# Two gated-linear and differential attention layers, feed-forward blocks and a mixer

A Trainium2 kernel in raw Bass, and a series of changes to it. Each change is traced through the code, then its result is given.

The sync engine loads weight chunks in pairs into raw[0] and raw[1], and the Pool engine splits each into a rounded part wh[u] and a remainder wl[u], counting w_ready. The tensor engine multiplies high and low parts of weights and activations, three products for each pair, into PSUM banks 2u and 2u + 1, while banks 4 to 7 serve attention, the gated linear recurrence and the norms. The scalar and vector engines drain these banks, apply exponentials, gates and norms, and add each block's result into x. All order between engines is by counted semaphores: tile_done and half_used let weights be refilled, banks_free lets banks be rewritten, and counts such as gla_copied and m_prod guard smaller buffers.

## The inputs

The reference program's inputs, by name, type and shape:

~~~text
x: float32 [1, 512, 1024]
c: float32 [1, 1024]
w_ada: float32 [2, 1024, 3072]
b_ada: float32 [2, 3072]
norm_g: float32 [2, 1024]
w_in: float32 [2, 1024, 3600]
conv_w: float32 [2, 4, 1024]
w_gk: float32 [2, 16, 256]
b_gk: float32 [2, 256]
gla_norm_g: float32 [2, 128]
qn_g: float32 [2, 64]
kn_g: float32 [2, 64]
lam_q1: float32 [2, 64]
lam_k1: float32 [2, 64]
lam_q2: float32 [2, 64]
lam_k2: float32 [2, 64]
diff_norm_g: float32 [2, 128]
w_out: float32 [2, 1024, 1024]
ffn1_norm_2: float32 [1, 1024]
ffn1_w_in_2: float32 [1, 1024, 5632]
ffn1_w_out_2: float32 [1, 2816, 1024]
mix_norm_2: float32 [1, 1024]
w_in_2: float32 [1, 1024, 7168]
sgu_norm_2: float32 [1, 1024]
sgu_w_2: float32 [1, 8, 128, 128]
sgu_b_2: float32 [1, 8, 128]
conv_w_2: float32 [1, 3, 1024]
w_proj_a_2: float32 [1, 1024, 1024]
w_proj_b_2: float32 [1, 1024, 1024]
w_out_2: float32 [1, 1024, 1024]
ffn2_norm_2: float32 [1, 1024]
ffn2_w_in_2: float32 [1, 1024, 5632]
ffn2_w_out_2: float32 [1, 2816, 1024]
final_norm_2: float32 [1024]
~~~

## The kernel

This version passes the check below. Parts that the changes do not touch are left out, as marked.

~~~python
import math
from contextlib import ExitStack
import numpy as np
import concourse.bass as bass
import concourse.mybir as mybir
F32 = mybir.dt.float32
F32R = mybir.dt.float32r
ALU = mybir.AluOpType
ACT = mybir.ActivationFunctionType
AX_X = mybir.AxisListType.X
P = 128
D = 1024
S = 512
KT = D // P
TB = S // P
EPS = 1e-6
LAYERS = 2
CHUNK = 64
NCH = S // CHUNK
HEADS = 4
DK = 64
RANK = 16
CONV_K = 4
GLA_QK = 256
WIDTH = 512
D_FF = 2816
FT = D_FF // P
FH = FT // 2
CW = 16 * P
FW = FH * P
NEG = -1.0e30
L_Q, L_K, L_V, L_CONV, L_Z, L_OUT = 2, 2, 2, 4, 4, 4
L_UNITS = L_Q + L_K + L_V + L_CONV + L_Z + L_OUT
M_V, M_U, M_CX, M_GB, M_MERGE, M_OUT = 4, 4, 8, 4, 16, 4
M_UNITS = M_V + M_U + M_CX + M_GB + M_MERGE + M_OUT
FFN_UNITS = FT + KT
FFN_CHUNKS = FT + 2 * KT
# ... lines 38 to 43 left out
STEPS = HEADS * TB
def lam_init(l):
    return 0.8 - 0.6 * math.exp(-0.3 * l)
def build(nc, ins, out):
    ctx = ExitStack()
    with ctx:
        def sem(name):
            return ctx.enter_context(nc.semaphore(name))
# ... lines 52 to 55 left out
        def at(name, shape, dt, offset):
            n = 4 * int(np.prod(shape[1:]))
            assert offset + n <= top, (name, offset + n, top)
            return nc.alloc_sbuf_tensor_at(name, shape, dt, offset=offset, align_bytes=4)
        def sb(name, shape, dt=F32):
            n = (4 * int(np.prod(shape[1:])) + 31) // 32 * 32
            t = at(name, shape, dt, cursor[0])
            cursor[0] += n
            return t
        ps = ctx.enter_context(nc.psum_tensor("ps", [P, 8, 512], F32))
# ... lines 66 to 104 left out
        def place(name, shape, dt=F32):
            n = (4 * int(np.prod(shape[1:])) + 31) // 32 * 32
            t = at(name, shape, dt, cursor[0])
            cursor[0] += n
            return t
# ... lines 110 to 116 left out
        at_k = cursor[0]
        k_tok = place("k_tok", [P, TB, WIDTH])
        kf = place("kf", [P, HEADS, S])
        v = place("v", [P, TB, WIDTH])
        zg = place("zg", [P, TB, 2 * WIDTH])
        at_p = cursor[0]
        prob = place("prob", [P, 2, 2, S])
        attn_t = place("attn_t", [P, 2, S])
        o_diff = place("o_diff", [P, TB, WIDTH])
        ss_qk = place("ss_qk", [P, 2, TB, 8])
        r_qk = place("r_qk", [P, 2, TB, 8])
        nrq = place("nrq", [P, TB, 8])
        smax = place("smax", [P, 2, 2])
        nbias = place("nbias", [P, 2, 2])
        zs = place("zs", [P, 2, 2])
        rz = place("rz", [P, 2, 2])
        ss_o = place("ss_o", [P, TB, 8])
        sd_o = place("sd_o", [P, TB, 8])
        r_o = place("r_o", [P, TB, 8])
        aend = place("aend", [P, 2, NCH])
        k_sq = at("k_sq", [P, TB, WIDTH], F32, at_p)
        states = at("states", [P, NCH, 2, 256], F32, arena)
        log_a = at("log_a", [P, TB, 256], F32, at_k)
        decay = at("decay", [P, TB, 256], F32, at_k + 4096)
        gv = at("gv", [P, TB, WIDTH], F32, at_p)
        soft = at("soft", [P, TB, 256], F32, at_p + 8192)
        wr_h = at("wr_h", [P, KT, P], F32R, at_p + 4096)
        o_gla = at("o_gla", [P, TB, WIDTH], F32, at_conv + 4 * S * 4)
        o = (o_gla, o_diff)
        wr_l = at("wr_l", [P, KT, P], F32R, at_p)
        cursor[0] = arena
# ... lines 148 to 280 left out
        N_SMALL = 16 * (len(small) + 3 + LAYERS)
        ADA_N = LAYERS * KT * 2
# ... lines 283 to 285 left out
            def load_pair(dram, size, i, chunk):
                for u in range(2):
                    if not (isinstance(i, int) and chunk == 0):
                        sp.wait_ge(w_ready, i * 2 + (chunk + u - 1))
                    sp.dma_start(raw[u][:, 0:size], dram[i * 2 + u]).then_inc(raw_landed[u], 16)
# ... lines 291 to 304 left out
        def _(pool):
            nc.gpsimd.memset(ones[:], 1.0).then_inc(pool_step, 1)
            nc.gpsimd.memset(ident[:], 0.0).then_inc(pool_step, 1)
            nc.gpsimd.memset(later[:], 1.0 / 16).then_inc(pool_step, 1)
            nc.gpsimd.memset(glr[:], 1.0).then_inc(pool_step, 1)
            pool.wait_ge(pool_step, 4)
            nc.gpsimd.affine_select(out=ident[:], in_=ident[:], compare_op=ALU.not_equal, fill=1.0, base=0,
                                    pattern=[[-1, P]], channel_multiplier=1).then_inc(pool_step, 1)
            nc.gpsimd.affine_select(out=later[:], in_=later[:], compare_op=ALU.is_gt, fill=0.0, base=0,
                                    pattern=[[-1, P]], channel_multiplier=1).then_inc(pool_step, 1)
            def split(size, i, chunk, unit, u):
                pool.wait_ge(raw_landed[u], i * 16 + (8 * chunk + 16))
                if size == CW:
                    if not (isinstance(i, int) and chunk == 0):
                        pool.wait_ge(tile_done, i * 4 + (2 * unit + 2 * u - 2))
                elif u == 0:
                    pool.wait_ge(half_used, i + (0 if unit < UNIT0["mixer"] else KT))
                else:
                    pool.wait_ge(tile_done, i * 2 + 2 * unit)
                pool.sem_inc(pool_saw, 1)
                nc.gpsimd.tensor_copy(wh[u][:, 0:size], raw[u][:, 0:size]).then_inc(w_high, 1)
                pool.wait_ge(w_high, i * 2 + (chunk + u + 1))
                nc.gpsimd.tensor_tensor(wl[u][:, 0:size], raw[u][:, 0:size], wh[u][:, 0:size].bitcast(F32),
                                        ALU.subtract).then_inc(w_ready, 1)
            chunk = 0
            for dram, count, size, unit, halves in segments:
                first = 0
                if chunk == 0:
                    split(size, 0, 0, 0, 0)
                    split(size, 0, 0, 0, 1)
                    first = 1
                else:
                    pool.wait_ge(tile_done, 2 * unit - 2)
                    if halves:
                        pool.wait_ge(half_used, halves)
                with pool.Fori(first, count // 2) as i:
                    for u in range(2):
                        split(size, i, chunk, unit, u)
                chunk += count
        N_CONST = 10
        @block.scalar
        def _(act):
            for dst, src in small:
                act.dma_start(dst[:], src).then_inc(small_in, 16)
            act.dma_start(lam_in[:], ins["lam"].to_broadcast([P, LAYERS * 4 * DK])
                          .rearrange("p (l a d) -> p l a d", l=LAYERS, a=4)).then_inc(small_in, 16)
            act.dma_start(o_g[:], ins["o_g"].to_broadcast([P, LAYERS * 2 * P])
# ... lines 352 to 356 left out
            def link(ins_):
                chain[0] += 1
                ins_.then_inc(act_step, 1)
                act.wait_ge(act_step, chain[0])
            def copied(unit):
                for u in range(2):
                    act.wait_ge(banks_free[u], unit + 4)
            def ada_load(n):
                l, k, half = n // (2 * KT), n // 2 % KT, n % 2
                if n >= 4:
                    act.wait_ge(ada_used, n - 3)
                act.dma_start(ada_w[n % 4][:], ins["w_ada"][l, k, :, half * 1536:half * 1536 + 1536]
                              ).then_inc(ada_landed[n % 4], 16)
            for n in range(4):
# ... lines 371 to 377 left out
            def squares(n, ms=range(KT)):
                for m in ms:
                    at_ = n * KT + m
                    if n == 0:
                        act.wait_ge(x_in, 16)
                    else:
                        act.wait_ge(x_ready, at_ - KT + 1)
                    if at_ >= 2:
                        act.wait_ge(sq_used, at_ - 1)
                    nc.scalar.activation(sq[:, m % 2], x[:, m], ACT.Square).then_inc(sq_ready, 1)
            def norm(n, splits=True):
                act.wait_ge(norm_ss, n + 1)
                nc.scalar.activation(norm_sd[:], ps[:, 6, 0:TB], ACT.Sqrt, bias=eps[:, 0:1],
                                     scale=1.0 / D).then_inc(norm_root, 1)
                if splits:
                    for k in range(KT):
                        high(f"norm{n}", k, xh[:, k])
            def high(name, k, dst):
                at_ = SPLIT0[name] + k
                act.wait_ge(tmp_ready, at_ + 1)
                nc.scalar.activation(dst, tmp[:, k % 2], ACT.Copy).then_inc(high_ready, 1)
            act.wait_ge(consts, N_CONST)
            for l in range(LAYERS):
                name = f"layer{l}"
# ... lines 402 to 411 left out
                for dst in (k_tok, v):
                    for u in range(2):
                        for t in range(2):
                            act.wait_ge(tile_done, 2 * unit + 2 * u + t + 1)
                            nc.scalar.activation(dst[:, 2 * t:2 * t + 2, 256 * u:256 * u + 256],
                                                 ps[:, 2 * u + t].rearrange("p (b c) -> p b c", b=2),
                                                 ACT.Copy).then_inc(banks_free[u], 1)
                    copied(unit)
                    act.sem_inc(qk_copied, 1)
                    unit += 2
                act.wait_ge(glr_done, l + 1)
                nc.scalar.activation(glr[0:RANK], ps[0:RANK, 4], ACT.Copy).then_inc(glr_copied, 1)
                act.wait_ge(qk_var, l + 1)
                nc.scalar.activation(r_qk[:], ss_qk[:], ACT.Sqrt, bias=eps[:, 0:1], scale=1.0 / DK
                                     ).then_inc(qk_root, 1)
                with act.Fori(0, L_CONV // 2) as i:
                    for u in range(2):
                        for t in range(2):
                            act.wait_ge(tile_done, i * 4 + (2 * unit + 2 * u + t + 1))
                            nc.scalar.activation(
                                u_in[:, bass.ds(i * 4 + (2 * u + t), 1), CONV_K - 1:], ps[:, 2 * u + t:2 * u + t + 1],
                                ACT.Copy).then_inc(banks_free[u], 1)
                            act.wait_ge(banks_free[u], i * 2 + (2 * (unit // 2) + t + 3))
                            act.sem_inc(conv_in, 1)
# ... lines 436 to 450 left out
                for h in range(HEADS):
                    act.wait_ge(k_turned, l * HEADS + h + 1)
                    nc.scalar.activation(kf[:, h], ps[:, 4 + h], ACT.Copy).then_inc(kf_ready, 1)
                def exps(s):
                    qb, h = s // HEADS, s % HEADS
                    n = P * (qb + 1)
                    if s >= 2:
                        act.wait_ge(attn_turned, l * STEPS + s - 1)
                    act.wait_ge(bias_ready, l * STEPS + s + 1)
                    for m in range(2):
                        nc.scalar.activation(prob[:, s % 2, m, 0:n], ps[:, 4 + m, 0:n], ACT.Exp,
                                             bias=nbias[:, s % 2, m:m + 1],
                                             scale=r_qk[:, 1, qb, 2 * h + m:2 * h + m + 1],
                                             accum_out=zs[:, s % 2, m:m + 1]).then_inc(exp_done, 1)
                def copy_turned(s):
                    n = P * (s // HEADS + 1)
                    act.wait_ge(attn_turned, l * STEPS + s + 1)
                    if s >= 2:
                        act.wait_ge(pv_done, l * STEPS + s - 1)
                    nc.scalar.activation(attn_t[:, s % 2, 0:n], ps[:, 6, 0:n], ACT.Copy
                                         ).then_inc(at_copied, 1)
                def copy_o(s):
                    qb, h = s // HEADS, s % HEADS
                    act.wait_ge(pv_done, l * STEPS + s + 1)
                    nc.scalar.activation(o_diff[:, qb, h * P:h * P + P], ps[:, 7, 0:P],
                                         ACT.Copy).then_inc(o_copied, 1)
                for s in range(STEPS + 2):
                    if s < STEPS:
# ... lines 479 to 486 left out
                link(nc.scalar.activation(soft[:], soft[:], ACT.Exp, scale=-1.0))
                nc.scalar.activation(soft[:], soft[:], ACT.Ln, bias=eps[:, 2:3]).then_inc(gate_soft, 1)
                act.wait_ge(decay_mm, 2 * l + 1)
                nc.scalar.activation(decay[:], ps[:, 6:8].rearrange("p a (b c) -> p (a b) c", b=2),
                                     ACT.Exp).then_inc(decay_exp, 1)
                act.wait_ge(decay_mm, 2 * l + 2)
                nc.scalar.activation(aend[:], ps[:, 4, 0:16].rearrange("p (a c) -> p a c", a=2),
                                     ACT.Exp).then_inc(decay_exp, 1)
                for tb in range(TB):
                    act.wait_ge(gv_turned, l * TB + tb + 1)
                    nc.scalar.activation(gv[:, tb], ps[:, 4 + tb % 2], ACT.Copy).then_inc(gv_ready, 1)
                for tb in range(TB):
                    act.wait_ge(gla_o, l * TB + tb + 1)
                    nc.scalar.activation(o_gla[:, tb].rearrange("p (a b c) -> p a b c", a=2, b=2),
                                         ps[:, 6:8, 0:256].rearrange("p b (a c) -> p a b c", a=2),
                                         ACT.Copy).then_inc(gla_copied, 1)
                act.wait_ge(o_var, l + 1)
                nc.scalar.activation(sd_o[:, :, 0:4], ss_o[:, :, 0:4], ACT.Sqrt, bias=eps[:, 1:2],
                                     scale=1.0 / P).then_inc(o_root, 1)
                nc.scalar.activation(sd_o[:, :, 4:8], ss_o[:, :, 4:8], ACT.Sqrt, bias=eps[:, 0:1],
                                     scale=1.0 / P).then_inc(o_root, 1)
                for j in range(2 * TB):
                    g, tb = j // TB, j % TB
                    act.wait_ge(o_turned, l * 8 + j + 1)
                    nc.scalar.activation(xh[:, 4 * g:4 * g + 4, tb * P:tb * P + P],
                                         ps[:, 4 + j % 4].rearrange("p (h c) -> p h c", h=4),
                                         ACT.Copy).then_inc(mix_high, 1)
                squares(l + 1)
            def ffn(name, n):
                norm(n)
                unit = UNIT0[name]
                split = SPLIT0[name]
                with act.Fori(0, FT // 2) as i:
                    for u in range(2):
# ... lines 521 to 523 left out
                        act.wait_ge(tmp_ready, i * 2 + (split + u + 1))
                        nc.scalar.activation(fh[:, bass.ds(i * 2 + u, 1)], tmp[:, u:u + 1], ACT.Copy
                                             ).then_inc(high_ready, 1)
                squares(n + 1)
            ffn("ffn1", 2)
            norm(3)
            unit = UNIT0["mixer"]
            for j in range(M_V):
                for t in range(2):
# ... lines 533 to 536 left out
            copied(unit + 2)
            act.sem_inc(m_v, 1)
            act.dma_start(ws_t[:], ins["sgu_w_t"]).then_inc(sgu_in, 16)
            act.dma_start(bs[:].rearrange("p h q -> p (h q)"), ins["sgu_b"].to_broadcast([P, KT * P])
# ... lines 541 to 546 left out
                        nc.scalar.activation(u2[:, bass.ds(i * 4 + (2 * u + t), 1)],
                                             ps[:, 2 * u + t:2 * u + t + 1],
                                             ACT.Gelu_apprx_tanh).then_inc(banks_free[u], 1)
            copied(unit + 2)
            act.sem_inc(m_u, 1)
            unit += M_U
            act.wait_ge(m_root_in, 1)
            nc.scalar.activation(ss_v[:, 1], ss_v[:, 0], ACT.Sqrt, bias=eps[:, 0:1], scale=1.0 / D
                                 ).then_inc(m_root, 1)
            with act.Fori(0, M_CX // 2) as i:
                for u in range(2):
                    act.wait_ge(tile_done, i * 4 + (2 * unit + 2 * u + 1))
                    act.wait_ge(m_prod, i * 2 + u)
                    nc.scalar.activation(gc[:, u], ps[:, 2 * u], ACT.Copy).then_inc(m_gc, 1)
            unit += M_CX
            for h in range(KT):
                high("sgu", h, ah[:, h])
            for m in range(KT):
                high("gb", m, bh[:, m])
            unit += M_GB
            for j in range(KT):
                for t in range(2):
                    act.wait_ge(tile_done, 2 * unit + 4 * j + t + 1)
                    if j:
                        act.wait_ge(m_sig_used, 2 * j)
                    nc.scalar.activation(gc[:, t], ps[:, t], ACT.Sigmoid).then_inc(m_sig, 1)
                act.wait_ge(m_sig, 2 * j + 2)
                act.sem_inc(banks_free[0], 2)
                high("merge", j, mh[:, j])
            squares(4)
# ... lines 577 to 579 left out
        def _(pe):
            def products(bank_ap, wt, xk, first, last):
                (w0, w1), (x0, x1) = wt, xk
                nc.tensor.matmul(bank_ap, w0, x0, start=first, stop=False)
                nc.tensor.matmul(bank_ap, w0, x1, start=False, stop=False)
                return nc.tensor.matmul(bank_ap, w1, x0, start=False, stop=last)
            def claim(i, unit, u):
                pe.wait_ge(banks_free[u], i * 2 + (unit + 2))
            def chunk_ready(i, chunk, u):
                pe.wait_ge(w_ready, i * 2 + (chunk + u + 1))
            def feature_unit(i, unit, chunk, u, moving):
                claim(i, unit, u)
                chunk_ready(i, chunk, u)
                for t in range(2):
                    mh_, ml_ = moving[t]
                    for k in range(KT):
                        cols = slice((t * KT + k) * P, (t * KT + k + 1) * P)
                        last = products(ps[:, 2 * u + t], (wh[u][:, cols], wl[u][:, cols]),
                                        (mh_[:, k], ml_[:, k]), k == 0, k == KT - 1)
                    last.then_inc(tile_done, 1)
            def token_unit(i, unit, chunk, u):
                claim(i, unit, u)
                chunk_ready(i, chunk, u)
                for tb in range(TB):
                    cols = slice(tb * P, tb * P + P)
                    dst = ps[:, 2 * u + tb // 2, (tb % 2) * 256:(tb % 2) * 256 + 256]
                    for k in range(KT):
                        w = slice(k * 256, k * 256 + 256)
                        nc.tensor.matmul(dst, xh[:, k, cols], wh[u][:, w], start=(k == 0), stop=False)
                        nc.tensor.matmul(dst, xl[:, k, cols], wh[u][:, w], start=False, stop=False)
# ... lines 610 to 613 left out
            def units(count, unit, chunk, body):
                with pe.Fori(0, count // 2) as i:
                    for u in range(2):
                        body(i, unit, chunk, u)
            both_x = [(xh, xl), (xh, xl)]
            def norm(n):
                pe.wait_ge(sumsq_ready, n + 1)
                for tb in range(TB):
                    last = nc.tensor.matmul(ps[:, 6, tb:tb + 1], sumsq[:, tb * P:tb * P + P], ones[:, 0:1],
                                            start=True, stop=True)
                last.then_inc(norm_ss, 1)
                pe.wait_ge(diag_ready, n + 1)
                nc.tensor.matmul(ps[:, 7], ones[:], sq[:, 1], start=True,
                                 stop=True).then_inc(norm_bc, 1)
            pe.wait_ge(consts, N_CONST)
            for l in range(LAYERS):
                pe.wait_ge(ada_sum, l + 1)
                for m in range(24):
                    last = nc.tensor.matmul(ps[:, 4, m:m + 1], acc[:, m * P:m * P + P], ones[:, 0:1],
                                            start=True, stop=True)
                last.then_inc(ada_cols, 1)
            for l in range(LAYERS):
                name = f"layer{l}"
                unit, chunk = UNIT0[name], CHUNK0[name]
                norm(l)
                pe.wait_ge(low_ready, SPLIT0[f"norm{l}"] + KT)
                units(L_Q, unit, chunk, lambda i, a, b, u: feature_unit(i, a, b, u, both_x))
                unit += L_Q
# ... lines 642 to 650 left out
                for h in range(HEADS):
                    pe.wait_ge(q_sq, l * HEADS + h + 1)
                    for tb in range(TB):
                        last = nc.tensor.matmul(ps[:, 5, tb * 8 + 2 * h:tb * 8 + 2 * h + 2],
                                                sq[:, h % 2, tb * P:tb * P + P], inhalf[:],
                                                start=True, stop=True)
                    last.then_inc(q_ss, 1)
# ... lines 658 to 670 left out
                def score(s):
                    qb, h = s // HEADS, s % HEADS
                    if s:
                        pe.wait_ge(exp_done, 2 * (l * STEPS + s))
                    for m in range(2):
                        rows = slice(64 * m, 64 * m + 64)
                        nc.tensor.matmul(ps[:, 4 + m, 0:P * (qb + 1)], q[rows, h, qb * P:qb * P + P],
                                         kf[rows, h, 0:P * (qb + 1)], start=True, stop=True
                                         ).then_inc(scores, 1)
                def turn(s):
                    pe.wait_ge(attn_ready, l * STEPS + s + 1)
                    if s:
                        pe.wait_ge(at_copied, l * STEPS + s)
                    for kb in range(s // HEADS + 1):
                        last = nc.tensor.transpose(ps[:, 6, kb * P:kb * P + P],
                                                   prob[:, s % 2, 0, kb * P:kb * P + P], ident[:])
                    last.then_inc(attn_turned, 1)
                def pv(s):
                    qb, h = s // HEADS, s % HEADS
                    pe.wait_ge(at_copied, l * STEPS + s + 1)
                    if s:
                        pe.wait_ge(o_copied, l * STEPS + s)
                    for kb in range(qb + 1):
                        last = nc.tensor.matmul(ps[:, 7, 0:P], attn_t[:, s % 2, kb * P:kb * P + P],
                                                v[:, kb, h * P:h * P + P], start=(kb == 0), stop=(kb == qb))
                    last.then_inc(pv_done, 1)
# ... lines 697 to 714 left out
                for tb in range(TB):
                    for p in range(2):
                        last = nc.tensor.matmul(ps[:, 4, p * NCH + 2 * tb:p * NCH + 2 * tb + 2],
                                                log_a[:, tb, p * P:p * P + P], inchunk[:], start=True,
                                                stop=True)
                last.then_inc(decay_mm, 1)
# ... lines 721 to 737 left out
                def outer(c):
                    if c >= 2:
                        pe.wait_ge(state_ready, l * NCH + c - 1)
                    rows = slice(64 * (c % 2), 64 * (c % 2) + 64)
                    for p in range(2):
                        last = nc.tensor.matmul(ps[:, 4 + c % 2, p * 256:p * 256 + 256],
                                                decay[rows, c // 2, p * P:p * P + P],
                                                gv[rows, c // 2, p * 256:p * 256 + 256],
                                                start=True, stop=True)
                    last.then_inc(outer_done, 1)
                def read_out(tb):
                    pe.wait_ge(state_ready, l * NCH + 2 * tb + 2)
                    if tb:
                        pe.wait_ge(gla_copied, l * TB + tb)
                    for half in range(2):
                        c = 2 * tb + half
                        for h in range(HEADS):
                            rows = slice(64 * (h % 2), 64 * (h % 2) + 64)
                            last = nc.tensor.matmul(
                                ps[64 * half:64 * half + 64, 6 + h % 2, (h // 2) * P:(h // 2) * P + P],
                                conv[rows, h // 2, c * CHUNK:(c + 1) * CHUNK],
                                states[rows, c, h // 2, (h % 2) * P:(h % 2) * P + P],
                                start=True, stop=True)
                    last.then_inc(gla_o, 1)
                for c in range(NCH):
                    outer(c)
                    if c >= 3 and c % 2:
                        read_out(c // 2 - 1)
                read_out(TB - 1)
                pe.wait_ge(gla_copied, (l + 1) * TB)
                for j in range(2 * TB):
                    g, tb = j // TB, j % TB
# ... lines 770 to 778 left out
            def ffn(name, n):
                norm(n)
                pe.wait_ge(low_ready, SPLIT0[f"norm{n}"] + KT)
                unit, chunk = UNIT0[name], CHUNK0[name]
                units(FT, unit, chunk, lambda i, a, b, u: feature_unit(i, a, b, u, both_x))
                unit += FT
                chunk += FT
                pe.wait_ge(low_ready, SPLIT0[name] + FT)
                with pe.Fori(0, KT // 2) as i:
                    for m in range(2):
                        claim(i, unit, m)
                        for half in range(2):
                            pe.wait_ge(w_ready, i * 4 + (chunk + 2 * m + half + 1))
                            for kk in range(FH):
                                k = half * FH + kk
# ... lines 794 to 796 left out
                            if half == 0:
                                last.then_inc(half_used, 1)
                        last.then_inc(tile_done, 2)
            ffn("ffn1", 2)
# ... lines 801 to 831 left out
        def _(dve):
            chain = [0]
            def link(ins_):
                chain[0] = chain[0] + 1
                ins_.then_inc(dve_step, 1)
                dve.wait_ge(dve_step, chain[0])
            def low(name, k, dst, hi):
                at_ = SPLIT0[name] + k
                dve.wait_ge(high_ready, at_ + 1)
                nc.vector.tensor_tensor(dst, tmp[:, k % 2], hi.bitcast(F32), ALU.subtract).then_inc(low_ready, 1)
            def tmp_free(name, k):
                at_ = SPLIT0[name] + k
                if at_ >= 2:
                    dve.wait_ge(low_ready, at_ - 1)
            def add_square(n, m):
                at_ = n * KT + m
                dve.wait_ge(sq_ready, at_ + 1)
                if m == 0:
                    ins_ = nc.vector.tensor_copy(sumsq[:], sq[:, 0])
                else:
                    dve.wait_ge(sq_used, at_)
                    ins_ = nc.vector.tensor_tensor(sumsq[:], sumsq[:], sq[:, m % 2], ALU.add)
                ins_.then_inc(sq_used, 1)
                if m == KT - 1:
                    dve.wait_ge(sq_used, at_ + 1)
                    dve.sem_inc(sumsq_ready, 1)
            def norm(n, gain, shift=None):
# ... lines 859 to 864 left out
                for k in range(KT):
# ... lines 866 to 872 left out
                    if shift is None:
                        nc.vector.scalar_tensor_tensor(out=tmp[:, k % 2], in0=x[:, k],
                                                       scalar=gain[:, k:k + 1], in1=ps[:, 7],
                                                       op0=ALU.mult, op1=ALU.mult).then_inc(tmp_ready, 1)
                    else:
                        link(nc.vector.tensor_tensor(tmp[:, k % 2], x[:, k], ps[:, 7], ALU.mult))
                        nc.vector.tensor_scalar(tmp[:, k % 2], tmp[:, k % 2], gain[:, k:k + 1],
# ... lines 880 to 884 left out
            def residual(n, unit, scale_of, whole_unit):
                for m in range(KT):
                    j, t = (m, 0) if whole_unit else (m // 2, m % 2)
                    u = j % 2
                    dve.wait_ge(tile_done, 2 * (unit + j) + (2 if whole_unit else t + 1))
                    nc.vector.scalar_tensor_tensor(out=x[:, m], in0=ps[:, 2 * u + t], scalar=scale_of(m),
                                                   in1=x[:, m], op0=ALU.mult, op1=ALU.add
                                                   ).then_inc(x_ready, 1)
                    dve.wait_ge(x_ready, (n - 1) * KT + m + 1)
                    dve.sem_inc(banks_free[u], 2 if whole_unit else 1)
                    if m:
                        add_square(n, m - 1)
                add_square(n, KT - 1)
            for u in range(2):
                dve.sem_inc(banks_free[u], 2)
            nc.vector.memset(inchunk[:], 0.0).then_inc(consts, 1)
            nc.vector.memset(inhalf[:], 0.0).then_inc(consts, 1)
            dve.wait_ge(consts, 2)
            for h in range(2):
                rows = slice(h * 64, h * 64 + 64)
                nc.vector.memset(inchunk[rows, h:h + 1], 1.0 / 16).then_inc(consts, 1)
                nc.vector.memset(inhalf[rows, h:h + 1], 1.0).then_inc(consts, 1)
            for i, value in enumerate((EPS, 64 * EPS, 1.0)):
                nc.vector.memset(eps[:, i:i + 1], value).then_inc(consts, 1)
            dve.wait_ge(pool_step, 6)
            nc.vector.memset(later[64:128, 0:64], 0.0).then_inc(consts, 1)
            dve.wait_ge(small_in, N_SMALL)
            nc.vector.tensor_tensor(qkg[:], qk_g[:, :, 0], qk_g[:, :, 1], ALU.mult).then_inc(dve_step, 1)
            nc.vector.tensor_tensor(lam_p[:], lam_in[:, :, 0:4:2], lam_in[:, :, 1:4:2], ALU.mult
                                    ).then_inc(dve_step, 1)
            dve.wait_ge(dve_step, 2)
            chain[0] = 2
            link(nc.vector.tensor_scalar(qkg[:], qkg[:], DK ** -0.5, None, ALU.mult))
            nc.vector.tensor_reduce(lam_s[:], lam_p[:], AX_X, ALU.add).then_inc(lam_ready, 1)
            for l in range(LAYERS):
                link(nc.vector.tensor_scalar(o_g[:, l, 1], o_g[:, l, 1], 1.0 - lam_init(l), None, ALU.mult))
            dve.wait_ge(c_ready, 1)
            for l in range(LAYERS):
                if l:
                    dve.wait_ge(ada_cols, l)
                for k in range(KT):
                    for half in range(2):
                        n = (l * KT + k) * 2 + half
                        cols = slice(half * 1536, half * 1536 + 1536)
                        dve.wait_ge(ada_landed[n % 4], 16 * (n // 4 + 1))
                        if k == 0:
                            ins_ = nc.vector.tensor_scalar(acc[:, cols], ada_w[n % 4][:], c_act[:, 0:1], None,
                                                           ALU.mult)
                        else:
                            dve.wait_ge(ada_used, n - 1)
                            ins_ = nc.vector.scalar_tensor_tensor(
# ... lines 936 to 938 left out
                dve.wait_ge(ada_used, (l + 1) * 2 * KT)
                dve.sem_inc(ada_sum, 1)
                dve.wait_ge(ada_cols, l + 1)
                link(nc.vector.tensor_tensor(mod[:, l], ps[:, 4, 0:24], b_ada[:, l], ALU.add))
# ... lines 943 to 945 left out
            for l in range(LAYERS):
                link(nc.vector.scalar_tensor_tensor(out=neglam[:, l:l + 1], in0=lam_e[:, l, 1:2],
                                                    scalar=-lam_init(l), in1=lam_e[:, l, 0:1],
                                                    op0=ALU.add, op1=ALU.subtract))
            dve.wait_ge(consts, N_CONST)
            for m in range(KT):
                add_square(0, m)
            for l in range(LAYERS):
# ... lines 954 to 1003 left out
                        o_g[:, l].unsqueeze(2).to_broadcast([P, 2, HEADS, P]), ALU.mult
                    ).then_inc(dve_step, 1)
                chain[0] += TB
                def biases(s):
                    qb, h = s // HEADS, s % HEADS
                    n = P * (qb + 1)
                    dve.wait_ge(scores, 2 * (l * STEPS + s) + 2)
                    for m in range(2):
                        ins_ = nc.vector.memset(ps[0:64, 4 + m, n - 64:n], NEG)
                        ins_.then_inc(dve_step, 1)
                        chain[0] += 1
                    dve.wait_ge(dve_step, chain[0])
                    link(nc.vector.tensor_reduce(smax[:, s % 2], ps[:, 4:6, 0:n], AX_X, ALU.max))
                    nc.vector.tensor_tensor(nbias[:, s % 2], smax[:, s % 2], nrq[:, qb, 2 * h:2 * h + 2], ALU.mult
                                            ).then_inc(bias_ready, 1)
                def combine(s):
                    n = P * (s // HEADS + 1)
                    dve.wait_ge(exp_done, 2 * (l * STEPS + s) + 2)
                    link(nc.vector.reciprocal(rz[:, s % 2], zs[:, s % 2]))
                    link(nc.vector.tensor_scalar(prob[:, s % 2, 1, 0:n], prob[:, s % 2, 1, 0:n], rz[:, s % 2, 1:2],
                                                 neglam[:, l:l + 1], ALU.mult, ALU.mult))
                    nc.vector.scalar_tensor_tensor(out=prob[:, s % 2, 0, 0:n], in0=prob[:, s % 2, 0, 0:n],
                                                   scalar=rz[:, s % 2, 0:1], in1=prob[:, s % 2, 1, 0:n],
                                                   op0=ALU.mult, op1=ALU.add).then_inc(attn_ready, 1)
                for s in range(STEPS + 1):
                    if s < STEPS:
                        biases(s)
                    if s:
                        combine(s - 1)
                dve.wait_ge(gate_mm, l + 1)
                nc.vector.tensor_scalar(log_a[:], ps[:, 4:6].rearrange("p a (b c) -> p (a b) c", b=2), 0.0,
                                        None, ALU.min).then_inc(gate_min, 1)
                dve.wait_ge(gate_soft, l + 1)
                nc.vector.tensor_tensor(log_a[:], log_a[:], soft[:], ALU.subtract).then_inc(loga_ready, 1)
                dve.wait_ge(gk_turned, l + 1)
                nc.vector.tensor_tensor(decay[:], ps[:, 6:8].rearrange("p a (b c) -> p (a b) c", b=2),
                                        decay[:], ALU.mult).then_inc(gk_ready, 1)
                for c in range(NCH):
                    dve.wait_ge(outer_done, l * NCH + c + 1)
                    for p in range(2):
                        if c == 0:
                            ins_ = nc.vector.tensor_copy(states[:, 0, p], ps[:, 4, p * 256:p * 256 + 256])
                        else:
                            if p == 0:
                                dve.wait_ge(state_ready, l * NCH + c)
# ... lines 1049 to 1054 left out
                dve.wait_ge(o_copied, (l + 1) * STEPS)
                dve.wait_ge(gla_copied, (l + 1) * TB)
                dve.wait_ge(gla_o, (l + 1) * TB)
                for g in range(2):
# ... lines 1059 to 1069 left out
                def mix_lows(j):
                    g, tb = j // TB, j % TB
                    dve.wait_ge(mix_high, l * 8 + j + 1)
                    hi = xh[:, 4 * g:4 * g + 4, tb * P:tb * P + P]
                    nc.vector.tensor_tensor(xl[:, 4 * g:4 * g + 4, tb * P:tb * P + P],
                                            ps[:, 4 + j % 4].rearrange("p (h c) -> p h c", h=4),
                                            hi.bitcast(F32), ALU.subtract).then_inc(mix_low, 1)
# ... lines 1077 to 1087 left out
            def ffn(name, n, gain):
                norm(n, gain)
                unit, split = UNIT0[name], SPLIT0[name]
                gate0 = 0 if name == "ffn1" else FT
                with dve.Fori(0, FT // 2) as i:
                    for u in range(2):
# ... lines 1094 to 1098 left out
                        dve.wait_ge(tmp_ready, i * 2 + (split + u + 1))
                        dve.sem_inc(banks_free[u], 2)
                        dve.wait_ge(high_ready, i * 2 + (split + u + 1))
                        nc.vector.tensor_tensor(fl[:, bass.ds(i * 2 + u, 1)], tmp[:, u:u + 1],
                                                fh[:, bass.ds(i * 2 + u, 1)].bitcast(F32), ALU.subtract
                                                ).then_inc(low_ready, 1)
                residual(n + 1, unit + FT, lambda m: 0.5, True)
            ffn("ffn1", 2, gains[:, 0])
            norm(3, gains[:, 1])
            unit = UNIT0["mixer"]
            nc.vector.memset(tpad[:], 0.0).then_inc(dve_step, 1)
            chain[0] += 1
            dve.wait_ge(dve_step, chain[0])
            dve.sem_inc(m_prod, 1)
            dve.wait_ge(m_v, 1)
            for tb in range(TB):
                link(nc.vector.tensor_tensor(v2_sq[:], v2[:, tb], v2[:, tb], ALU.mult))
                link(nc.vector.tensor_reduce(ss_v[:, 0, tb:tb + 1], v2_sq[:], AX_X, ALU.add))
            dve.sem_inc(m_root_in, 1)
            dve.wait_ge(m_root, 1)
            link(nc.vector.reciprocal(ss_v[:, 2], ss_v[:, 1]))
            for tb in range(TB):
                link(nc.vector.tensor_scalar(v2[:, tb], v2[:, tb], ss_v[:, 2, tb:tb + 1], None, ALU.mult))
            dve.sem_inc(m_vn, 1)
            unit += M_V + M_U
            for j in range(M_CX):
# ... lines 1125 to 1127 left out
                link(nc.vector.tensor_tensor(tpad[:, u, 1:S + 1], ps[:, 2 * u + 1], gc[:, u], ALU.mult))
                dve.sem_inc(banks_free[u], 2)
                dve.sem_inc(m_prod, 1)
                link(nc.vector.tensor_scalar(cv[:, j], tpad[:, u, 0:S], conv2_w[:, j, 0:1], None, ALU.mult))
                for tap in (1, 2):
# ... lines 1133 to 1175 left out
def _tiles(w):
    return w.reshape(-1, P, w.shape[-1]).transpose(1, 0, 2)
def _feature_chunks(a, b):
    n = a.shape[1] // P
    both = np.stack([_tiles(a).reshape(P, KT, n, P), _tiles(b).reshape(P, KT, n, P)])
    return both.transpose(3, 1, 0, 2, 4).reshape(n, P, CW)
def _pair_chunks(w):
    n = w.shape[1] // P
    t = _tiles(w).reshape(P, KT, n // 2, 2, P)
    return t.transpose(2, 0, 3, 1, 4).reshape(n // 2, P, CW)
def _token_chunks(w):
    n = w.shape[1] // 256
    return _tiles(w).reshape(P, KT, n, 256).transpose(2, 0, 1, 3).reshape(n, P, CW)
def _half_chunks(w):
    t = w.reshape(2, FH, P, KT, P)
    return t.transpose(3, 0, 2, 1, 4).reshape(2 * KT, P, FW)
def _columns(a):
    a = a.reshape(*a.shape[:-1], -1, P)
    return np.moveaxis(a, -1, 0)
def kernel(x, c, w_ada, b_ada, norm_g, w_in, conv_w, w_gk, b_gk, gla_norm_g, qn_g, kn_g, lam_q1, lam_k1,
# ... lines 1196 to 1240 left out
    ins = {name: nc.dram_tensor(name, a.shape, F32, kind="ExternalInput").ap() for name, a in arrays.items()}
    out = nc.dram_tensor("y_t", (P, KT, S), F32, kind="ExternalOutput").ap()
# ... lines 1243 to 1246 left out
~~~

## The check

Each version is built for the chip and then run in the instruction-level simulator with its race detector on. The run must end, and the outputs must be finite and agree with the reference within bounds. A version can fail by a data race (a PSUM bank conflict among them), a semaphore race, a deadlock, NaN or inf, wrong values, a read of memory that it has not written, or a refusal by the build. The simulator fills memory that was never written with NaN and refuses most reads of bytes that still belong to an earlier tile.

## Change 1, to the kernel above

~~~diff
--- before.py
+++ after.py
@@ -318,7 +318,7 @@
                     if not (isinstance(i, int) and chunk == 0):
                         pool.wait_ge(tile_done, i * 4 + (2 * unit + 2 * u - 2))
                 elif u == 0:
-                    pool.wait_ge(half_used, i + (0 if unit < UNIT0["mixer"] else KT))
+                    pool.wait_ge(half_used, i + (1 if unit < UNIT0["mixer"] else KT + 1))
                 else:
                     pool.wait_ge(tile_done, i * 2 + 2 * unit)
                 pool.sem_inc(pool_saw, 1)
~~~

This change raises by one the count of half_used that split on the Pool engine waits for before it refills wh[0] with a half-size chunk, for units before the mixer and after it. Two things are to be checked: whether half_used can reach the new count before the chunk being split is needed by pe, and whether the wait still covers the last read of wh[0] by pe.

In ffn on pe, each down unit reads two halves, and only `if half == 0:` leads to `last.then_inc(half_used, 1)`. On Pool, the changed branch of split runs for the half-size chunks, pair i = 0 to 7 of the down weights. For pair 0 before the mixer it now asks half_used for 0 + 1. No down unit has run, so half_used is 0.

The first down unit on pe stands at `pe.wait_ge(w_ready, i * 4 + (chunk + 2 * m + half + 1))`, which is chunk + 1 for i = m = half = 0. The splits before it gave w_ready one count each, chunk in all. The next count comes from the subtraction at the end of the very split in which Pool is waiting. Pool waits for pe and pe waits for Pool.

As for coverage, refilling wh[0] for pair i must follow the i earlier half-0 reads. A count of i + 1 covers those, so no read is overwritten; the extra count is the read of the chunk not yet written. Without down units no tile_done reaches residual, and act's `squares(n + 1)` stays parked on x_ready.

Verdict: it deadlocks.

Result: the version deadlocked.

~~~text
DeadlockException: Deadlock detected!
simulate(): machine quiescent with 41 timeline(s) still parked — deadlock:
  core 0 I-1553: parked on SemWait { wait: SyncWait { sync_type: semaphore, id: 126, ant_name: Some("x_ready"), wait_mode: sem_ge_imm, wait_value: Some(17), wait_reg: None }, receive_overhead_ns: 4 }
  core 0 I-4447: parked on DeviceAcquire { device: Engine { engine: PE, component: WAIT_STAGE }, role: OTHER, parts: DeviceParts { mask: 65535, mode: 0 } }
  core 0 I-4447: parked on SemWait { wait: SyncWait { sync_type: semaphore, id: 103, ant_name: Some("w_ready"), wait_mode: sem_ge_reg, wait_value: None, wait_reg: Some("PE_tmp_4444") }, receive_overhead_ns: 29 }
  core 0 I-4448: parked on DeviceAcquire { device: Engine { engine: PE, component: WAIT_STAGE }, role: OTHER, parts: DeviceParts { mask: 65535, mode: 0 } }
[cut]
~~~

## Change 2, to the kernel above

~~~diff
--- before.py
+++ after.py
@@ -318,7 +318,7 @@
                     if not (isinstance(i, int) and chunk == 0):
                         pool.wait_ge(tile_done, i * 4 + (2 * unit + 2 * u - 2))
                 elif u == 0:
-                    pool.wait_ge(half_used, i + (0 if unit < UNIT0["mixer"] else KT))
+                    pool.wait_ge(half_used, i + (1 if unit < UNIT0["mixer"] else KT + 1))
                 else:
                     pool.wait_ge(tile_done, i * 2 + 2 * unit)
                 pool.sem_inc(pool_saw, 1)
@@ -336,7 +336,7 @@
                 else:
                     pool.wait_ge(tile_done, 2 * unit - 2)
                     if halves:
-                        pool.wait_ge(half_used, halves)
+                        pool.wait_ge(half_used, halves + 1)
                 with pool.Fori(first, count // 2) as i:
                     for u in range(2):
                         split(size, i, chunk, unit, u)
@@ -556,7 +556,7 @@
             with act.Fori(0, M_CX // 2) as i:
                 for u in range(2):
                     act.wait_ge(tile_done, i * 4 + (2 * unit + 2 * u + 1))
-                    act.wait_ge(m_prod, i * 2 + u)
+                    act.wait_ge(m_prod, i * 2 + (u + 1))
                     nc.scalar.activation(gc[:, u], ps[:, 2 * u], ACT.Copy).then_inc(m_gc, 1)
             unit += M_CX
             for h in range(KT):
@@ -626,6 +626,7 @@
                 nc.tensor.matmul(ps[:, 7], ones[:], sq[:, 1], start=True,
                                  stop=True).then_inc(norm_bc, 1)
             pe.wait_ge(consts, N_CONST)
+            pe.sem_inc(half_used, 1)
             for l in range(LAYERS):
                 pe.wait_ge(ada_sum, l + 1)
                 for m in range(24):
~~~

This change adds one increment of half_used on pe after its consts wait, raises the half_used waits in split and the segment loop by one, and raises the m_prod wait on act by one. Two things are to be checked: whether every wait on half_used moves by the same one as its count, and whether m_prod can reach i * 2 + (u + 1) without the gc copy that waits for it.

The new `pe.sem_inc(half_used, 1)` stands before every matmul on pe, so half_used is 1 plus the half-0 reads done. Before the mixer, pair i in split asks for i + 1, which is i reads. Pair 0 asks for 1 and needs no matmul; pair 7 asks for 8, which is seven reads. After the mixer it asks for KT + 1 + i, which is 8 + i reads, and a segment with nonzero halves asks for halves + 1, which is halves reads. Count and waits move by the same one, so wh[0] is refilled after the same read.

On dve, m_prod gets 1 after tpad is cleared and 1 after each product. Let j = 2i + u. After j products it is j + 1, and act's copy j now waits for j + 1, so it follows product j - 1. That product needs gc copy j - 1, which act has already issued, and not copy j. Copy 0 needs only the 1 given before `dve.wait_ge(m_v, 1)`. The largest wait is 8, reached after product 6. The wait orders copy and product more tightly and closes no circle.

Verdict: it passes the check.

Result: the version passed the check.

## Change 3, to the kernel above

~~~diff
--- before.py
+++ after.py
@@ -336,7 +336,7 @@
                 else:
                     pool.wait_ge(tile_done, 2 * unit - 2)
                     if halves:
-                        pool.wait_ge(half_used, halves)
+                        pool.wait_ge(half_used, halves + 1)
                 with pool.Fori(first, count // 2) as i:
                     for u in range(2):
                         split(size, i, chunk, unit, u)
~~~

This change raises by one the count of half_used that the Pool engine waits for before a segment with nonzero halves, and leaves the waits in split and the increments on pe unchanged. Two things are to be checked: whether half_used can reach halves + 1 before that segment's first split, and whether the waits on half_used inside split stay consistent with the count at the segment's start.

Each unit adds two to tile_done, so `pool.wait_ge(tile_done, 2 * unit - 2)` leaves the last unit before a segment open. For the segment after ffn1, split's first wait asks for the same 2 * unit - 2. Only halves therefore covers the last down unit's read of wh[0]. ffn1 makes KT // 2 times 2, that is 8, such reads, so halves is 8 there and the new wait asks for 9.

half_used stands at 8 when ffn1 is finished. A ninth count comes only from the down loop of the second ffn, which follows the mixer. On pe a mixer unit passes through `chunk_ready`, which waits for w_ready of a mixer chunk. That count is made by split, behind the wait at which Pool stands. Pool waits for the second ffn, that waits for the mixer on pe, and the mixer waits for Pool.

The waits inside split are consistent by themselves: ffn1's pairs ask for 0 to 7 and the later pairs for 8 to 15, against counts from 0 and from 8. The later ones are never reached, and act starves on tile_done for the mixer's first unit.

Verdict: it deadlocks.

Result: the version deadlocked.

~~~text
DeadlockException: Deadlock detected!
simulate(): machine quiescent with 56 timeline(s) still parked — deadlock:
  core 0 I-1593: parked on SemWait { wait: SyncWait { sync_type: semaphore, id: 105, ant_name: Some("tile_done"), wait_mode: sem_ge_imm, wait_value: Some(133), wait_reg: None }, receive_overhead_ns: 8 }
  core 0 I-1595: parked on DeviceAcquire { device: Engine { engine: Activation, component: WAIT_STAGE }, role: OTHER, parts: DeviceParts { mask: 65535, mode: 0 } }
  core 0 I-1597: parked on DeviceAcquire { device: Engine { engine: Activation, component: WAIT_STAGE }, role: OTHER, parts: DeviceParts { mask: 65535, mode: 0 } }
  core 0 I-1599: parked on DeviceAcquire { device: Engine { engine: Activation, component: WAIT_STAGE }, role: OTHER, parts: DeviceParts { mask: 65535, mode: 0 } }
[cut]
~~~

## Change 4, on top of change 2

~~~diff
--- before.py
+++ after.py
@@ -1110,7 +1110,7 @@
             nc.vector.memset(tpad[:], 0.0).then_inc(dve_step, 1)
             chain[0] += 1
             dve.wait_ge(dve_step, chain[0])
-            dve.sem_inc(m_prod, 1)
+            dve.sem_inc(m_prod, 2)
             dve.wait_ge(m_v, 1)
             for tb in range(TB):
                 link(nc.vector.tensor_tensor(v2_sq[:], v2[:, tb], v2[:, tb], ALU.mult))
~~~

This change makes the vector engine add two rather than one to m_prod after it has cleared tpad, while the act wait stays at i * 2 + (u + 1). Two things are to be checked: whether the act wait on m_prod still covers the product that read gc[:, u] two steps earlier, and whether every other use of m_prod remains correct with the larger starting count.

Let j = 2i + u. Copy j on act overwrites gc[:, u], last read by product j - 2. The wait asks m_prod for j + 1. With a start of 2, that means j - 1 products are counted, numbers 0 to j - 2. Product j - 2 is the last of these, so its read is covered. Copies 0 and 1 need no product: they ask for 1 and 2, and the single increment of 2 meets both.

The count must also mean completed work. The Trainium skill, "PSUM — Partial Sum Buffer", says that a sequencer-only increment may fire while an earlier engine instruction is in flight. Here each product is inside `link(...)`, which waits on dve_step before the increment. The first increment likewise follows `dve.wait_ge(dve_step, chain[0])` for the cleared tpad.

The printed uses of m_prod are this increment, the one after each product, and act's wait. The last wait, j = 7, asks for 8, which is reached after six products, 0 to 5. No product needs a copy with a larger number than its own, so act and dve both advance.

Verdict: it passes the check.

Result: the version passed the check.

## Change 5, to the kernel above

~~~diff
--- before.py
+++ after.py
@@ -497,9 +497,8 @@
                     nc.scalar.activation(gv[:, tb], ps[:, 4 + tb % 2], ACT.Copy).then_inc(gv_ready, 1)
                 for tb in range(TB):
                     act.wait_ge(gla_o, l * TB + tb + 1)
-                    nc.scalar.activation(o_gla[:, tb].rearrange("p (a b c) -> p a b c", a=2, b=2),
-                                         ps[:, 6:8, 0:256].rearrange("p b (a c) -> p a b c", a=2),
-                                         ACT.Copy).then_inc(gla_copied, 1)
+                    nc.scalar.activation(o_gla[:, tb], ps[:, 6 + tb % 2], ACT.Copy
+                                         ).then_inc(gla_copied, 1)
                 act.wait_ge(o_var, l + 1)
                 nc.scalar.activation(sd_o[:, :, 0:4], ss_o[:, :, 0:4], ACT.Sqrt, bias=eps[:, 1:2],
                                      scale=1.0 / P).then_inc(o_root, 1)
@@ -556,7 +555,7 @@
             with act.Fori(0, M_CX // 2) as i:
                 for u in range(2):
                     act.wait_ge(tile_done, i * 4 + (2 * unit + 2 * u + 1))
-                    act.wait_ge(m_prod, i * 2 + u)
+                    act.wait_ge(m_prod, i * 2 + (u + 1))
                     nc.scalar.activation(gc[:, u], ps[:, 2 * u], ACT.Copy).then_inc(m_gc, 1)
             unit += M_CX
             for h in range(KT):
~~~

This change makes act copy one whole bank, ps[:, 6 + tb % 2], into o_gla[:, tb] in place of a rearranged read of two half banks, and raises its m_prod wait by one. Two things are to be checked: whether m_prod can reach i * 2 + (u + 1) before the gc copy, and whether read_out places all heads of tb in that bank in o_gla's column order.

On dve, m_prod is 1 after tpad is cleared and gains 1 after each product. With j = 2i + u, act's copy j now asks for j + 1, which is products 0 to j - 1. Product j - 1 uses gc copy j - 1, already issued on act, and never copy j. Copy 0 asks for the 1 already given. This place holds.

read_out writes head h to `6 + h % 2, (h // 2) * P:(h // 2) * P + P`. For every tb, heads 0 and 2 lie in bank 6 and heads 1 and 3 in bank 7, each in columns 0 to 255. o_gla[:, tb] has 512 columns, four heads of 128 in order. The new copy reads all 512 columns of one bank: for an even tb, heads 0 and 2 and then columns 256 to 511; for an odd tb, heads 1 and 3 and then the same columns.

read_out never writes columns 256 to 511. They keep what an earlier stage left; the product that made decay read both banks whole. So o_gla holds two heads, of which at most one is in its place, and old data for the rest. The output is wrong.

Verdict: it gives wrong values.

Result: the version gave wrong values.

~~~text
output 0 (1, 512, 1024): relative error 1.297e+00 (under 2e-2 is asked for); farthest at (0, 136, 113): 2.9442992210388184 for -3.723924160003662
~~~
